# A change to a kernel

A Trainium2 kernel in Tile. Each change is traced through the code before it is run; then its result is given, and at the end why.

## The inputs

From the reference program:

~~~python
D_MODEL = 1024
BATCH = 1
SEQ = 1024
DEPTH = 1
CHUNK = 64
RET_HEADS = 4
RET_QK_DIM = 256
RET_V_DIM = 256
RET_QK = RET_HEADS * RET_QK_DIM
RET_V = RET_HEADS * RET_V_DIM
POOL_WINDOWS = (2, 4, 8, 16)
POOL_GROUPS = 4
POOL_GROUP_DIM = 256
POOL_WIDTH = POOL_GROUPS * POOL_GROUP_DIM
N_BRANCH = 2
IN_WIDTH = 2 * RET_QK + 2 * RET_V + POOL_WIDTH + N_BRANCH * D_MODEL
D_FF = 2816
ROPE_BASE = 10000.0
NORM_EPS = 1e-6
FFN_RES_WEIGHT = 0.5
kernel_name = "hybrid_retention_pool_macaron"
_drawn_inputs = setup_inputs
def setup_inputs(seed: int = 0) -> dict:
    key = jax.random.key(seed)
    ks = jax.random.split(key, 20)
    f32 = jnp.float32
    def nrm(k, shape, fan_in):
        return jax.random.normal(k, shape, f32) * (fan_in ** -0.5)
    def gain(k, shape):
        return 1.0 + 0.02 * jax.random.normal(k, shape, f32)
    return {
        "x": jax.random.normal(ks[0], (BATCH, SEQ, D_MODEL), f32),
        "norm_ffn1": gain(ks[1], (DEPTH, D_MODEL)),
        "ffn1_w_in": nrm(ks[2], (DEPTH, D_MODEL, 2 * D_FF), D_MODEL),
        "ffn1_w_out": nrm(ks[3], (DEPTH, D_FF, D_MODEL), D_FF),
        "norm_mix": gain(ks[4], (DEPTH, D_MODEL)),
        "w_in": nrm(ks[5], (DEPTH, D_MODEL, IN_WIDTH), D_MODEL),
        "gate_bias": 0.02 * jax.random.normal(ks[6], (DEPTH, N_BRANCH, D_MODEL), f32),
        "pool_w": nrm(ks[7], (DEPTH, POOL_GROUPS, POOL_GROUP_DIM, POOL_GROUP_DIM), POOL_GROUP_DIM),
        "pool_scale": gain(ks[8], (DEPTH, POOL_WIDTH)),
        "w_ret_up": nrm(ks[9], (DEPTH, RET_V, D_MODEL), RET_V),
        "w_pool_up": nrm(ks[10], (DEPTH, POOL_WIDTH, D_MODEL), POOL_WIDTH),
        "w_out": nrm(ks[11], (DEPTH, D_MODEL, D_MODEL), D_MODEL),
        "norm_ffn2": gain(ks[12], (DEPTH, D_MODEL)),
        "ffn2_w_in": nrm(ks[13], (DEPTH, D_MODEL, 2 * D_FF), D_MODEL),
        "ffn2_w_out": nrm(ks[14], (DEPTH, D_FF, D_MODEL), D_FF),
        "norm_final": gain(ks[15], (D_MODEL,)),
    }
def setup_inputs(seed=0):
    import zlib
    import numpy as np
    out = dict(_drawn_inputs(seed))
    spreads = {}
    factors = {'norm_ffn1': 5.562,
     'norm_mix': 3.919,
     'gate_bias': 8.0,
     'pool_scale': 20.9,
     'norm_ffn2': 21.38,
     'norm_final': 8.187}
    for name, (base, spread) in spreads.items():
        noise = np.random.default_rng([zlib.crc32(name.encode()), seed]).standard_normal(out[name].shape)
        drawn = base * np.exp(spread * noise) if base else spread * noise
        out[name] = __import__('jax').numpy.asarray(drawn.astype(out[name].dtype))
    for name, factor in factors.items():
        out[name] = (out[name] * factor).astype(out[name].dtype)
    return out
~~~

## The kernel

This version passes the check below. Parts that the changes do not touch are left out, as marked.

~~~python
from collections import deque
from contextlib import ExitStack, nullcontext
from itertools import chain
import numpy as np
import concourse.bass as bass
from concourse import mybir
from concourse._compat import with_exitstack
F32 = mybir.dt.float32
F32R = mybir.dt.float32r
BF16 = mybir.dt.bfloat16
AF = mybir.ActivationFunctionType
ALU = mybir.AluOpType
ADD, SUB, MUL = ALU.add, ALU.subtract, ALU.mult
P = 128
S = 1024
D = 1024
KT = D // P
H = S // 2
DFF = 2816
FT = DFF // P
FH = FT // 2
NH = 4
HD = 256
CHUNK = 64
EPS = 1e-6
V_FFN1, V_MIX, V_FFN2, V_FINAL, V_SCALE, V_B0, V_B1, V_ONE = (i * KT for i in range(8))
NV = 8 * KT
C_ID, C_ONE, C_CNT, C_VDEC, C_DSQ, C_DEC = 0, P, 2 * P, 2 * P + 64, 2 * P + 96, 2 * P + 128
NC = 2 * P + 160
# ... lines 30 to 36 stand in the diff
         "q0 k0 q1 t0 p0 t1 p1 t2 p2 t3 p3 t4 k1 t5 q2 t6 k2 t7 q3 g0 k3 g1 g2 g3".split()]
class Flow:
    def __init__(self):
        self.back, self.rate = deque(), 2
    def run(self, steps):
        ahead = deque()
        for step in chain(steps, [None] * LOOK):
            if step is not None:
                step[0]()
            ahead.append(step)
            if len(ahead) > LOOK:
                done = ahead.popleft()
                if done is not None:
                    done[1]()
                    self.some(self.rate)
    def some(self, n):
        while n and self.back:
            self.back.popleft()()
            n -= 1
    def until(self, ready):
        while not ready():
            self.back.popleft()()
    def add(self, *work):
        self.back.extend(work)
@with_exitstack
def block_kernel(ctx: ExitStack, tc, x, x_tok, vecs, f1_in, f1_out, w_in, w_v, pool_w, w_ret, w_pool, w_o,
                 f2_in, f2_out, gain_row, rope, decay, consts, out):
    nc = tc.nc
    mm = nc.tensor.matmul
    tt = nc.vector.tensor_tensor
    stt = nc.vector.scalar_tensor_tensor
    act = nc.scalar.activation
    copy = nc.scalar.copy
    soon = tc.high_priority
    flow = Flow()
    cp = ctx.enter_context(tc.tile_pool(name="cp", bufs=1))
    sb = ctx.enter_context(tc.tile_pool(name="sb", bufs=1))
    ps = ctx.enter_context(tc.tile_pool(name="ps", bufs=N_PS, space=bass.MemoryType.PSUM))
    dr = ctx.enter_context(tc.tile_pool(name="dr", bufs=1, space=bass.MemoryType.DRAM))
    def mv(name):
        return sb.tile([P, 2, H], F32R, tag="mv", bufs=N_MV, name=name)
    def tl2(name):
        return sb.tile([P, 2, H], F32R, tag="tl", bufs=N_TL, name=name)
    def wt(name):
        return sb.tile([P, 2, 8, P], F32R, tag="wt", bufs=N_WT, name=name)
    def raw(name):
        return sb.tile([P, S], F32, tag="raw", bufs=N_RAW, name=name)
    def tl(name):
        return sb.tile([P, S], F32, tag="tl", bufs=N_TL, name=name)
    def t4(name):
        return sb.tile([P, S], F32, tag="t4", bufs=N_T4, name=name)
    def c2(name):
        return sb.tile([P, H], F32, tag="c2", bufs=N_C2, name=name)
    def bank(name):
        return ps.tile([P, H], F32, tag="ps", name=name)
    def sum_bank(name):
        return ps.tile([P, H], F32, tag="sum", bufs=N_SUM, name=name)
    def load(dst, src):
        nc.sync.dma_start(dst, src)
    def spill(name, n, width=S):
        return [dr.tile([P, width], F32, tag=f"{name}{i}", name=f"{name}{i}") for i in range(n)]
    def half(t, j):
        return t[:, j * H : (j + 1) * H]
    def flat(w, j, n, at=0):
        return w[:, j, at : at + n].rearrange("p a b -> p (a b)")
    def split(hi, lo, src):
        copy(hi, src)
        tt(lo, src, hi.bitcast(F32), SUB)
    def split_scaled(hi, lo, src, by):
        act(hi, src, AF.Copy, scale=by)
        stt(lo, src, by, hi.bitcast(F32), MUL, SUB)
    def operand(src, name):
        m = mv(name)
        split(m[:, 0], m[:, 1], src)
        return m
    def weights(src, name):
        w = wt(name)
        n = src.shape[-1] // P
        split(flat(w, 0, n), flat(w, 1, n), src)
        return w
# ... lines 117 to 120 left out
    def parts(m, at=slice(None)):
# ... lines 122 to 139 left out
    def inverse_root(sums, n, name, by=None):
        m = sums.shape[-1]
        def st(k):
            return sb.tile([P, 8], F32, tag="st", bufs=10, name=f"{name}{k}")[:, :m]
# ... lines 144 to 154 left out
        r = sb.tile([P, 8], F32, tag="rt", bufs=3, name=f"{name}r")[:, :m]
# ... lines 156 to 159 left out
    def token_sums(ssq, tiles, name):
        sums = bank(f"{name}sum")
        for k, j in enumerate(tiles):
# ... lines 163 to 173 left out
    def spread_by_dma(r, name, dst):
# ... lines 175 to 178 left out
        copy(rows, b)
        line = dr.tile([n, P], F32, tag=f"{name}line", name=f"{name}line")
        load(line, rows)
        load(dst, line.rearrange("j p -> (j p)").unsqueeze(0).to_broadcast([P, n * P]))
    class Norm:
        def __init__(self, name):
            self.name, self.ssq, self.seen = name, None, set()
        def square(self, mt, tokens, src):
# ... lines 187 to 192 left out
            else:
                q = c2(f"{self.name}q{mt}_{tokens.start}")[:, : tokens.stop - tokens.start]
                act(q, src, AF.Square)
                tt(dst, dst, q, ADD)
    class Next(Norm):
# ... lines 198 to 208 left out
        def put(self, n, i, src, by=None):
# ... lines 210 to 225 left out
        def t2(self, i):
            R11, R12, R22 = self.tiles[i, 0], self.tiles[i, 1], self.tiles[i + 4, 1]
            t1 = self.t1s[i] = c2(f"{self.name}t1{i}")
            tt(t1, R12, R11, SUB)
# ... lines 230 to 241 left out
        def inner(self, n):
# ... lines 243 to 246 left out
            def less(d, a, b):
                tt(d, a[0], b[0], SUB)
                q = c2(f"{self.name}less{len(self.raws)}")[:, :HD]
                tt(q, a[1], b[1], SUB)
                tt(d, d, q, ADD)
            def less_whole(d, a, t):
                tt(d, a[0], t, SUB)
# ... lines 254 to 268 left out
            if name == "t3":
                for z, (m, sl) in enumerate(form("t3")):
# ... lines 271 to 276 left out
        def t4_(self, i):
            R21, T2 = self.tiles[i + 4, 0], self.tiles[i, 0]
            stt(R21, R21, self.g(i + 4), T2, MUL, SUB)
            self.put("T4", i, R21)
        def work(self, *steps):
            for f in steps:
                for i in range(4):
                    flow.add(lambda f=f, i=i: f(i))
        def stats(self, sums=None):
# ... lines 286 to 291 left out
            flow.add(go)
# ... lines 293 to 300 left out
    def strassen(nx, src, outs, order, inner=False, ready=False):
        t, G = {}, [{} for _ in outs]
        width = len(outs) * H
        tag = outs[0][0]
        def fresh(n):
            return raw(f"{tag}{n}")[:, :width]
# ... lines 307 to 311 left out
        def sums():
            if "S1" in t:
                return
            t["S1"] = fresh("S1")
            tt(t["S1"], t["L21"], t["L22"], ADD)
            t["S3"] = t.pop("L21")
            tt(t["S3"], t["L11"], t["S3"], SUB)
        def s2():
            if "S2" not in t:
                t["S2"] = t.pop("L11")
                tt(t["S2"], t["S1"], t["S2"], SUB)
        def s4():
            s2()
            t["S4"] = t["S2"]
            tt(t["S4"], t["L12"], t["S4"], SUB)
        def prep(n, make=None):
            def go():
# ... lines 329 to 334 left out
                if n == "S2":
                    s2()
                t["w", n] = weights(t[n], f"{tag}w{n}")
# ... lines 338 to 344 left out
        def b1(z):
# ... lines 346 to 349 left out
            with soon():
                copy(g["b"], g["a"])
        def b6(z):
            prod(z, "b", "S2", "T2", False, False)
            with soon():
                copy(u(z, "v"), G[z]["b"])
# ... lines 356 to 359 left out
        def b5(z):
            prod(z, "b", "S1", "T1", False, False)
            G[z]["b5"] = True
            fourth(z)
        def b7(z):
            G[z]["e"] = bank(f"{outs[z][0]}e")
            prod(z, "e", "S3", "T3", True, False)
            with soon():
                copy(u(z, "p7"), G[z]["e"])
# ... lines 369 to 390 left out
        def prep_inner():
# ... lines 392 to 397 left out
            tt(d1, d0, a0, SUB)
            tt(e0, a0, b0, SUB)
            tt(e1, a1, d1, SUB)
            wa, wo = weights(a, f"{tag}wS4"), weights(o, f"{tag}win")
            t["in"] = {"p1": (wa, 0), "p2": (wa, 2), "p4": (wa, 6), "p5": (wo, 0), "p6": (wo, 2), "p7": (wo, 4),
                       "p3": (wo, 6)}
        def small(dst, n, x, start):
            w, k = t["in"][n]
            flow.until(lambda: ("in", x) in nx.M)
            for z, (m, at) in enumerate(nx.M["in", x]):
                mm3(dst, parts(w, k + z), parts(m, at), start and z == 0, z == 1)
        def body_inner():
# ... lines 410 to 413 left out
            with soon():
                copy(ea[:, near], x)
            small(A[:, near], "p2", "x21", False)
            small(y, "p5", "t1", True)
            small(x, "p6", "t2", False)
            with soon():
                copy(ea[:, far], x)
                tt(ea[:, far], y, ea[:, far], ADD)
            small(A[:, far], "p3", "x22", False)
            small(B[:, near], "p4", "t4", False)
            second(0, ea)
            small(x, "p7", "t3", False)
            with soon():
                copy(eb[:, near], x)
# ... lines 428 to 431 left out
        def first_prep():
# ... lines 433 to 435 left out
            t["w", "L11"] = weights(t["L11"], f"{tag}wL11")
        by = [steps(first_prep, b1), steps(prep("S2", sums), b6), steps(prep("S1", sums), b5),
              steps(prep("S3", sums), b7), steps(prep("L12"), b2), None, steps(prep("L22"), b4)]
        by[5] = [(prep_inner, body_inner)] if inner else steps(prep("S4", s4), b3)
        return by
    def in_turn(nx, made, first=range(7), middle=(0, 3, 1, 4, 2, 5, 6), final=(0, 1, 3, 2, 5, 4, 6), apart=0):
        made = list(made)
        for k, p in enumerate(made):
# ... lines 444 to 446 left out
            for z, n in enumerate(order[: 7 - late]):
                if (k + 1, z) == (nx.within, 1):
                    flow.add(*(lambda i=i: nx.inner(i) for i in range(3)))
                yield from by[n]
                if (k + 1, n) == (nx.within, 5):
                    yield none, lambda: flow.add(lambda: nx.inner(3))
# ... lines 453 to 455 left out
    def plain(M, nk, src, name, evac):
        t = {}
        for q in range(0, nk, 4):
            def prep(q=q):
                if q == 0:
                    r = raw(f"{name}raw")
                    load(r[:, : nk * P], src)
                    t["w"] = weights(r[:, : nk * P], f"{name}w")
# ... lines 464 to 478 left out
    def ffn_in(nx, w, ops, name, start=None):
        R, T, B, T4 = ops
        hid = {}
        def group(g):
            gate_up = []
            def evac(which, in0, in1):
# ... lines 485 to 494 left out
                else:
                    copy(dst, in0)
                if tile == 0:
                    flow.add(lambda: tt(dst, dst, half(nx.rms(), j), MUL))
            def end():
# ... lines 500 to 502 left out
                flow.add(lambda: tt(up, up, nx.rms(), MUL), swish, lambda: tt(up, gate, up, MUL))
# ... lines 504 to 507 left out
                lo, hi, e = hid.pop(k), up, {}
                R11, R12, R21, R22 = half(lo, 0), half(lo, 1), half(hi, 0), half(hi, 1)
                def w1():
                    e["n"], e["m"] = t4(f"{name}n{k}"), c2(f"{name}m{k}")
                    tt(half(e["n"], 0), R12, R11, SUB)
                    tt(half(e["n"], 1), R22, R12, SUB)
                    load(B[k], e["n"])
                def w2():
                    tt(R12, R22, half(e["n"], 0), SUB)
                    load(R[k], lo)
                    load(T[k], hi)
                def w3():
                    tt(e["m"], R21, R12, SUB)
                    load(T4[k], e["m"])
                    done.add(k)
                flow.add(w1, w2, w3)
            return f"{name}{g}_", evac, end
        done = ops_done.setdefault(name, set())
        def made(row, groups):
            at = slice(0, S) if len(groups) == 2 else slice(H, S)
            return lambda *how: strassen(nx, [w[row, n, :, at] for n in range(4)], [group(g) for g in groups], *how)
        if not start:
            return in_turn(nx, (made(k, gs) for k, gs in enumerate(SWIGLU)))
        (g, other), *rest = SWIGLU_FIRST
        rows = [made(n + 1, gs) for n, gs in enumerate(rest)]
        return chain(plain_group(nx, start, *group(g)),
# ... lines 534 to 555 left out
    def ffn_out(ops, ready, w, res, name, sink, end, final=None, beside=iter(())):
        R, T, B, T4 = ops
        t, acc = {}, {}
        S1, S2, S3 = {}, {}, {}
        def both(key, k, src):
            if k % 2 == 0:
                t[key] = (tl if key[0] != "L" else raw)(f"{name}{key}{k}")
                n = min(2, FH - k)
                for z in range(n):
                    load(half(t[key], z), src(k + z))
            return half(t[key], k % 2)
        def block(n, k):
            r = raw(f"{name}L{n}{k}")[:, : wide(k)]
            load(r.rearrange("p (k c) -> p k c", c=H), w[n, k : min(k + 2, FH)].rearrange("k p c -> p k c"))
            return r
        def wide(k):
            return min(2, FH - k) * H
        def kept(store, k):
            store[k] = sb.tile([P, S], F32, tag="mv", bufs=N_MV, name=f"{name}s{len(store)}_{k}")[:, : wide(k)]
            return store[k]
        W = {}
        def weights_of(n, k, make):
            if k % 2 == 0:
                W[n] = weights(make(), f"{name}{n}w{k}")
            return W[n], 4 * (k % 2)
        def half_of(n, k, src):
            if k % 2 == 0:
                W[n] = wt(f"{name}{n}w{k}")
            split(flat(W[n], 0, 4, 4 * (k % 2)), flat(W[n], 1, 4, 4 * (k % 2)), src)
            return W[n], 4 * (k % 2)
        def of(t, k):
            return half(t, k % 2)
        def w2(k):
            L12 = block(3, k)
            tt(S2[k], L12, S2[k], SUB)
            return L12
        def p1(k):
            flow.until(lambda: k in ready)
            if k % 2 == 0:
                t["x"] = block(0, k), block(1, k), block(2, k)
                kept(S1, k), kept(S2, k), kept(S3, k)
            r = t["r"] = tl(f"{name}r{k}")
            load(r, R[k])
            if 3 <= k:
                residual(k - 3)
            return half_of("p1", k, of(t["x"][0], k)), half(r, 0)
        def p6(k):
            L11, L21, L22 = (of(b, k) for b in t["x"])
            s1, s2, s3 = (of(s[k - k % 2], k) for s in (S1, S2, S3))
            tt(s1, L21, L22, ADD)
            tt(s2, s1, L11, SUB)
            tt(s3, L11, L21, SUB)
            return half_of("p6", k, s2), half(t["r"], 1)
        def p2(k):
            r = t["r"] = tl(f"{name}q{k}")
            load(half(r, 0), T[k][:, :H])
            load(half(r, 1), B[k][:, H:])
            return weights_of("p2", k, lambda: w2(k)), half(r, 0)
        def p7(k):
            return weights_of("p7", k, lambda: S3[k]), half(t["r"], 1)
        def p5(k):
            return weights_of("p5", k, lambda: S1[k]), both("T1", k, lambda z: B[z][:, :H])
        def p3(k):
            return weights_of("p3", k, lambda: S2[k]), both("R22", k, lambda z: T[z][:, H:])
        def p4(k):
            return weights_of("p4", k, lambda: block(2, k)), both("T4", k, lambda z: T4[z])
        bk = {}
        def step(n, f, k, where, start, after):
            o = {}
            def prep():
                o["w"], X = f(k)
                o["m"] = operand(X, f"{name}{n}m{k}")
            def body():
                if start and k == 0:
                    for i in range(4):
                        bk[where, i] = (sum_bank if where == "b" and i < N_SUM else bank)(f"{name}{n}{where}{i}")
                for i in range(4):
# ... lines 633 to 639 stand in the diff
            if not final:
                return acc[mt][:, tokens]
            j = tokens.start // H
            o = (mt % 2 - j) * H
            return acc[mt // 2, j][:, o + tokens.start : o + tokens.stop]
        def quarter(mt, j):
            return at(mt, slice(j * H, (j + 1) * H))
        def residual(n):
            if not final:
                acc[n] = t4(f"{name}acc{n}")
                load(acc[n], res[n])
                return
            o, j = n // 2, n % 2
            acc[o, j] = t4(f"{name}acc{o}{j}")
            for z in range(2):
                load(half(acc[o, j], z), res[2 * o + z][:, j * H : (j + 1) * H])
        def onto(mt, j, where, i, last=True):
            q = quarter(mt, j)
            with soon():
                stt(q, bk[where, i], 0.5, q, MUL, ADD)
            if last:
                n = HD if final and j == 0 else H
                flow.add(lambda: sink(mt, slice(j * H, j * H + n), q[:, :n]))
        def after1(i):
            h = c2(f"{name}p1{i}")
            with soon():
                act(h, bk["a", i], AF.Copy, scale=0.5)
                tt(quarter(i, 1), quarter(i, 1), h, ADD)
            def rest():
                for j in (1, 0):
                    tt(quarter(i + 4, j), quarter(i + 4, j), h, ADD)
            flow.add(rest)
        def after6(i):
            onto(i, 1, "b", i, False)
        def after2(i):
            onto(i, 0, "a", i)
        def after7(i):
            onto(i + 4, 1, "b", i, False)
            if final:
                q = at(i + 4, final.FAR)
                with soon():
                    stt(q, bk["b", i][:, HD:], 0.5, q, MUL, ADD)
        def after5(i):
            onto(i + 4, 1, "a", i)
        def after3(i):
            onto(i, 1, "a", i)
            if i == 3:
                end(0, acc)
        def after4(i):
            onto(i + 4, 0, "b", i)
            if i == 3:
                end(1, acc)
        flow.rate = 1
        for k in range(FH):
            yield step("p1", p1, k, "a", True, after1)
            yield step("p6", p6, k, "b", True, after6)
        flow.rate = 2
        for k in range(FH):
            yield step("p2", p2, k, "a", False, after2)
            yield step("p7", p7, k, "b", False, after7)
        for k in range(FH):
            yield step("p5", p5, k, "a", True, after5)
        for k in range(FH):
            yield step("p3", p3, k, "a", False, after3)
        if not final:
            for k in range(FH):
                yield step("p4", p4, k, "b", False, after4)
            return
        L, X = {}, {}
        def near(k):
            def prep():
                l = both("L22", k, lambda z: w[2, z])
                r = both("T4", k, lambda z: T4[z])
                L[k], X[k] = (operand(v, f"{name}p4{n}{k}") for v, n in ((l, "w"), (r, "m")))
            def body():
                flow.rate = 1
                for i in range(4):
                    mm3(bk["b", i][:, :HD], parts(L[k], slice(i * P, (i + 1) * P)), parts(X[k], slice(0, HD)), False,
                        k == FH - 1)
                    if k == FH - 1:
                        q = at(i + 4, slice(0, HD))
                        with soon():
                            stt(q, bk["b", i][:, :HD], 0.5, q, MUL, ADD)
                        flow.add(lambda i=i, q=q: sink(i + 4, slice(0, HD), q))
                        if i == 3:
                            end(1, acc)
                if k in turns:
                    mt, z = turns[k]
                    final.turn(mt, z, [at(mt + i, slice(HD + z * P, HD + (z + 1) * P)) for i in range(4)])
            return prep, body
        turns = {2: (0, 0), 3: (0, 1), 5: (4, 0), 6: (4, 1)}
        banks = {}
        def far(z, ks):
            def body():
                flow.rate = 4
                if z not in banks:
                    banks[z] = sum_bank(f"{name}far{z}")
                for k in ks:
                    x = parts(X[k], slice(HD + z * P, HD + (z + 1) * P))
                    for n, (i, j) in enumerate(((0, 0), (0, 1), (1, 0))):
                        mm(banks[z], x[i], L[k][:, j], start=k == 0 and n == 0, stop=k == FH - 1 and n == 2,
                           skip_group_check=True)
                if k == FH - 1:
                    final.rows(z, banks[z])
            return none, body
        for k in range(FH):
            yield near(k)
        for z in range(2):
            for n in range(0, FH, 3):
                yield far(z, range(n, min(n + 3, FH)))
    first = Next("n1", V_FFN1, within=3)
    xt = {mt: t4(f"x{mt}") for mt in range(KT)}
    ra, rb = raw("ra"), raw("rb")
    lead = half(ra, 0), half(ra, 1), half(rb, 0), half(rb, 1)
    def quarters(j, mts):
        for mt in mts:
            first.tiles[mt, j] = half(xt[mt], j)
            load(first.tiles[mt, j], x[mt, :, j * H : (j + 1) * H])
    load(lead[0], f1_in[0, 0, :, :H])
    quarters(0, range(4))
    load(lead[2], f1_in[0, 1, :, :H])
    load(lead[1], f1_in[0, 3, :, :H])
    quarters(0, range(4, 8))
    load(lead[3], f1_in[0, 2, :, :H])
    quarters(1, range(4))
    quarters(1, range(4, 8))
    load(cst, consts)
    first.work(first.r11, first.r21, first.r12, first.r22, first.p22, first.t2, first.t1, first.t3, first.t4_)
    x_sums = sb.tile([P, 8], F32, tag="ss", bufs=2, name="x_sums")
    def x_square(t):
        r = tl(f"xs{t}")
        load(r, x_tok[t])
        act(r, r, AF.Square, accum_out=x_sums[:, t : t + 1])
    for t in range(8):
        flow.add(lambda t=t: x_square(t))
    first.stats(x_sums)
    ops1 = spill("r", FH), spill("t", FH), spill("b", FH), spill("m", FH, H)
    h1, h2 = spill("h1", KT), spill("h2", KT)
    qs, ks, vs, gs, pooled = (spill(n, KT) for n in ("q", "k", "v", "g", "p"))
    gates = spill("gt", 2 * KT)
    pm, ret = spill("pm", KT), spill("ret", KT)
    def ffn1():
        for n, step in enumerate(ffn_in(first, f1_in, ops1, "a", lead)):
# ... lines 783 to 789 stand in the diff
            if part == 0:
                nx.work(nx.r11, nx.r22, nx.t2, nx.t1, nx.t3, nx.p22)
            else:
                nx.work(nx.r21, nx.t4_)
                nx.stats()
        return end
    end1 = end_of(mix)
    tab, stored = {}, set()
    def await_stored(*names):
        flow.until(lambda: stored.issuperset(names))
    def rotary_tables():
        for n, z in (("cos", 0), ("sin", 1)):
            tab[n] = t4(n)
            load(tab[n], rope[z])
            tt(tab[n], tab[n], mix.rms(), MUL)
    def project(kind, n):
        name = f"{kind}{n}"
        pair = []
        scaled = kind in "gpt"
        def evac(which, in0, in1):
            if not pair:
                pair.extend((t4(f"{name}A"), t4(f"{name}B")))
            tile, j = which
            dst = half(pair[tile], j)
            if in1 is None:
                if scaled:
                    tt(dst, in0, half(mix.rms(), j), MUL)
                else:
                    copy(dst, in0)
                return
            tt(dst, in0, in1, ADD)
            if scaled:
                tt(dst, dst, half(mix.rms(), j), MUL)
        def rotate(j):
            t = {}
            def a():
                if not tab:
                    rotary_tables()
                t["b"], t["c"] = c2(f"{name}b{j}"), c2(f"{name}c{j}")
                t["A"], t["B"] = (half(z, j) for z in pair)
                t["cos"], t["sin"] = half(tab["cos"], j), half(tab["sin"], j)
                tt(t["b"], t["B"], t["sin"], MUL)
                tt(t["c"], t["A"], t["sin"], MUL)
            def b():
                tt(t["A"], t["A"], t["cos"], MUL)
                tt(t["A"], t["A"], t["b"], SUB)
            def c():
                tt(t["B"], t["B"], t["cos"], MUL)
                tt(t["B"], t["B"], t["c"], ADD)
            return a, b, c
        def keep(dst):
            for i, z in enumerate(pair):
                load(dst[2 * n + i], z)
            stored.add(name)
        def swish(i):
            act(pair[i], pair[i], AF.Silu)
            load(gs[2 * n + i], pair[i])
            if i:
                stored.add(name)
        def gate(i):
            z, mt = pair[i], 2 * n + i
            act(z, z, AF.Sigmoid, bias=vec[:, V_B0 + mt : V_B0 + mt + 1])
            load(gates[mt], z)
            if i:
                stored.add(name)
        def window(i):
            win = 2 << n
            t = {}
            def double(step):
                s = t.get("s", pair[i])
                o = t["s"] = t4(f"{name}s{i}_{step}")
                tt(o[:, step:], s[:, step:], s[:, : S - step], ADD)
                copy(o[:, :step], s[:, :step])
            def mean():
                z, s = pair[i], t["s"]
                edge = sb.tile([P, 16], F32, tag="edge", bufs=2, name=f"{name}e{i}")
                tt(edge, s[:, :16], cst[:, C_CNT + 16 * n : C_CNT + 16 * n + 16], MUL)
                tt(edge, edge, z[:, :16], SUB)
                stt(s, s, 1.0 / win, z, MUL, SUB)
                copy(s[:, :16], edge)
                load(pooled[2 * n + i], s)
                if i:
                    stored.add(name)
            return *(lambda b=b: double(1 << b) for b in range(n + 1)), mean
        def end():
            if kind in "qk":
                flow.add(*rotate(0), *rotate(1), lambda: keep(qs if kind == "q" else ks))
            elif kind == "p":
                flow.add(*window(0), *window(1))
            else:
                f = swish if kind == "g" else gate
                flow.add(lambda: f(0), lambda: f(1))
        return name, evac, end
    def values(order, inner):
        L11, L21, L22, L12 = range(4)
        raws, w, b, U = {}, {}, {}, {}
        def block(n, h):
            r = raw(f"v_{n}{h}_{len(w)}")
# ... lines 888 to 894 left out
        def p6(h):
            l21, l22 = block(L21, h), block(L22, h)
            tt(l21, l21, l22, ADD)
            raws["S1", h] = l21
            tt(raws["a", h], l21, raws["a", h], SUB)
            return raws["a", h]
        def p5(h):
            return raws.pop(("S1", h))
        def p3(h):
# ... lines 904 to 906 left out
            tt(l12, l12, s2, SUB)
            return l12
        def p7(h):
            l11, l21 = block(L11, h), block(L21, h)
            tt(l11, l11, l21, SUB)
            return l11
        def p4(h):
# ... lines 914 to 927 left out
        def keep(o, j, key, t):
# ... lines 929 to 931 left out
            if t == 3:
                stored.update(f"v{2 * o + z}{j}" for z in range(2))
                if (o, j) == (0, 0):
                    flow.add(units[0].loads, units[0].operands, pools[0][0])
                if (o, j) == (0, 1):
                    flow.add(pools[1][0], pools[2][0])
        def u1(t):
            copy(of("U1", t), b["a"][t])
        def c11(t):
            copy(of("C11", t), b["a"][t])
            flow.add(lambda: keep(0, 0, "C11", t))
        def onto(dst, where, src, *out):
            def go(t):
                tt(of(dst, t), b[where][t], of(src, t), ADD)
                if out:
                    flow.add(lambda: keep(*out, dst, t))
            return go
        def product(name, form, where, start, after):
            def prep(h):
                w[name, h] = weights(name(h), f"vw{len(w)}")
# ... lines 952 to 966 left out
        return dict(zip(order, (product(p1, "R11", "a", True, u1),
                                product(p2, "R21", "a", False, c11),
                                product(p6, "T2", "x", True, onto("U2", "x", "U1")),
                                product(p5, "T1", "x", False, onto("U4", "x", "U1")),
                                product(p3, "R22", "x", False, onto("U1", "x", "U1", 0, 1)),
                                product(p7, "T3", "y", True, onto("U4", "y", "U4", 1, 1)),
                                product(p4, "T4", "y", False, onto("U2", "y", "U2", 1, 0)))))
    def projections():
# ... lines 975 to 978 left out
        for n, step in enumerate(in_turn(mix, [*made, values])):
# ... lines 980 to 984 left out
        flow.rate = 2
    M = {}
    def pool(n):
        Mg, w = {}, []
        def prep():
# ... lines 990 to 996 left out
            w.append(weights(r, f"pw{n}"))
# ... lines 998 to 1011 left out
    def pool_up():
        for mt in range(KT):
            def evac(dst, mt=mt):
                gt = raw(f"pg{mt}")
# ... lines 1016 to 1021 left out
    def fillers():
        for n, (prep, body) in enumerate(pools):
            yield prep if n == 3 else none, body
        yield from pool_up()
# ... lines 1026 to 1030 left out
    class Unit:
# ... lines 1032 to 1034 left out
        def loads(self):
# ... lines 1036 to 1044 left out
            if self.nh == 0:
                self.dec = sb.tile([P, H], F32, tag="dec", bufs=1, name=f"dec{self.h}")
                load(self.dec, decay[self.h])
                self.ss = sb.tile([P, 8], F32, tag="ss", bufs=2, name=f"ss{self.h}")
                self.vs = sb.tile([P, 8], F32, tag="vs", bufs=2, name=f"vs{self.h}")
# ... lines 1050 to 1055 left out
        def scores(self):
            a, b = bank(f"sa{self.name}"), bank(f"sb{self.name}")
# ... lines 1058 to 1074 left out
            with soon():
                copy(low_cb, two[:, :, 1])
                tt(own_cb, two[:, :, 0], low_cb, ADD)
                tt(own_cb, own_cb, own, MUL)
            self.sa = sb.tile([P, 2, H], F32R, tag="t4", bufs=N_T4, name=f"sma{self.name}")
            self.sb = sb.tile([P, 2, HD], F32R, tag="c2", bufs=N_C2, name=f"smb{self.name}")
            split(self.sa[:, 0], self.sa[:, 1], ca)
            split(self.sb[:, 0], self.sb[:, 1], cb[:, :HD])
# ... lines 1083 to 1098 left out
                    for i in range(2):
                        o = (2 * z + t) * P
                        nc.tensor.transpose(b[:, t * HD + i * P : t * HD + (i + 1) * P],
                                            half(self.src["k"], i)[:, o : o + P], ident)
                split(m[:, 0], m[:, 1], b)
                self.kt.append(m)
        def cell(self, b, t):
            return b[:, t * HD : (t + 1) * HD]
        def span(self, z, state, states):
            ob = bank(f"ob{self.name}{z}")
            for j, t, m, o in ((0, 0, self.sa, 2 * z * P), (0, 1, self.sa, 2 * z * P + P), (1, 1, self.sb, z * P)):
                mm3(self.cell(ob, t), parts(m, slice(o, o + P)), parts(self.V[z], slice(j * HD, (j + 1) * HD)),
                    j == 0 and t == 0, j == t and state is None)
            if state is not None:
                for t in range(2):
                    o = (2 * z + t) * P
                    for i in range(2):
                        mm3(self.cell(ob, t), parts(self.Q[i], slice(o, o + P)),
                            parts(state, slice(i * HD, (i + 1) * HD)), False, i == 1)
            last = self.nh == 1 and z == 1
            if not last:
                begun = state is not None
                for i in range(2):
                    for j in range(2):
                        o = j * HD + i * P
                        mm3(self.cell(states, i), parts(self.kt[z], slice(o, o + P)),
                            parts(self.V[z], slice(j * HD, (j + 1) * HD)), not begun and i == 0 and j == 0, j == 1)
                state = sb.tile([P, 2, H], F32R, tag="t4", bufs=N_T4, name=f"state{self.name}{z}")
                split(state[:, 0], state[:, 1], states)
            if z == 0:
                self.O[self.nh] = t4(f"o{self.name}")
            o = self.O[self.nh]
            copy(half(o, z), ob)
            for t in range(2):
                junk = c2(f"junk{self.name}{z}{t}")
                act(junk[:, :HD], o[:, z * H + t * HD : z * H + (t + 1) * HD], AF.Square,
                    accum_out=col(self.ss, 4 * self.nh + 2 * z + t))
            return state
        def first(self, before):
            if self.nh == 0:
                self.states, state = sum_bank(f"st{self.h}"), None
            else:
                self.states, state = before.states, before.state
            self.state = self.span(0, state, self.states)
        def second(self):
            self.state = self.span(1, self.state, self.states)
            if self.nh == 1:
                r = inverse_root(self.ss, HD, f"ir{self.h}", (head(C_DSQ, self.h), head(C_DEC, self.h)))
                for nh in range(2):
                    for t in range(4):
                        sl = self.O[nh][:, t * HD : (t + 1) * HD]
                        act(sl, sl, AF.Copy, scale=col(r, 4 * nh + t))
        def finish(self, last=False):
            for i in range(2):
                await_stored(f"g{self.h}")
                g = (tl if last else t4)(f"rg{self.h}{i}")
                load(g, gs[2 * self.h + i])
                for nh in range(2):
                    b = bank(f"ot{self.h}{nh}{i}")
                    for t in range(4):
                        o = t * HD + i * P
                        nc.tensor.transpose(b[:, t * P : (t + 1) * P], self.O[nh][:, o : o + P], ident)
                    tt(half(g, nh), b, half(g, nh), MUL)
                if last:
                    up.tiles.update({(2 * self.h + i, j): half(g, j) for j in range(2)})
                else:
                    load(ret[2 * self.h + i], g)
    o_forms = [{n: dr.tile([P, 2, 8, P], F32, tag=f"of{k}{n}", name=f"of{k}{n}")
                for n in ("L11", "S2", "S1", "S3", "L12", "S4", "L22")} for k in range(2)]
    def out_weights(k):
        t = {}
        def block(n):
            r = raw(f"o{k}{n}_{len(t)}")
            t[len(t)] = r
# ... lines 1173 to 1179 stand in the diff
            t["S"] = block(1)
            tt(t["S"], t["S"], block(2), ADD)
            keep("S1", t["S"])
        def s2():
            tt(t["S"], t["S"], block(0), SUB)
            keep("S2", t["S"])
        def s4():
            tt(t["S"], block(3), t["S"], SUB)
            keep("S4", t["S"])
        def s3():
            r = block(0)
            tt(r, r, block(1), SUB)
            keep("S3", r)
        def l12():
            keep("L12", block(3))
        def l22():
            keep("L22", block(2))
        return l11, l12, s3, s1, s2, s4, l22
    units = [Unit(h, nh) for h in range(NH) for nh in range(2)]
    up = Next("ru", V_ONE, within=0)
    def take():
        for kt in range(6):
            r = t4(f"ret{kt}")
            load(r, ret[kt])
# ... lines 1204 to 1210 stand in the diff
                if f is not None:
                    yield f
        def first(n):
            if n + 1 < len(units):
                after = units[n + 1]
                if after.nh == 1:
                    after.follow(units[n])
                after.operands()
            units[n].first(units[n - 1])
        def turned(n):
            units[n].turned()
            if n + 1 < len(units):
                units[n + 1].loads()
        yield none, units[0].scores
        yield from fill()
        yield none, lambda: turned(0)
        yield from fill()
        for n, u in enumerate(units):
            yield none, lambda n=n: first(n)
            if n == 0:
                yield from fill()
            if n + 1 < len(units):
                yield none, units[n + 1].scores
# ... lines 1234 to 1239 stand in the diff
                yield none, lambda n=n: turned(n + 1)
            yield from fill(2 if n < 2 else 1)
        yield none, take
        yield from fill(2)
        yield none, lambda: units[-1].finish(True)
        yield none, lambda: up.work(up.r22, up.t2, up.t1, up.t3, up.r21, up.p22, up.t4_)
        yield from fill(2 * KT)
    mg = Next("mg", V_ONE, within=0)
    def group(i):
        pair, G, done = [], {}, []
        name = f"ru{i}"
        order = [(1, 1), (0, 0), (0, 1), (1, 0)] if i < 2 else [(0, 0), (1, 1), (1, 0), (0, 1)]
        def gate(which):
            z, j = which
            mt = i + 4 * z
            g = G[which] = tl(f"rg{mt}{j}")
            load(half(g, 0), half(gates[mt], j))
            load(half(g, 1), half(pm[mt], j))
        def evac(which, in0, in1):
            if not pair:
                pair.extend((t4(f"{name}A"), t4(f"{name}B")))
                gate(which)
            n = order.index(which)
            if n < 3:
                gate(order[n + 1])
            z, j = which
            dst, g = half(pair[z], j), G[which]
            mg.tiles[i + 4 * z, j] = dst
            if in1 is None:
                tt(dst, in0, half(g, 0), MUL)
            else:
                tt(dst, in0, in1, ADD)
                flow.add(lambda: tt(dst, dst, half(g, 0), MUL))
            flow.add(lambda: tt(dst, dst, half(g, 1), ADD))
            done.append(which)
            forms = {(0, 0): [mg.r11], (1, 1): [mg.p22], (1, 0): [mg.r21]}.get(which, [])
            if which != (1, 0) and len({(0, 0), (0, 1), (1, 1)}.intersection(done)) == 3:
                forms += [mg.t2, mg.t3, mg.t1]
            if len(done) == 4:
                forms += [mg.t4_]
            flow.add(*(lambda f=f: f(i) for f in forms))
        return name, evac, none
    def output(i):
        pair = []
        name = f"wo{i}"
        def begun():
            if not pair:
                pair.extend(t4(f"{name}{z}") for z in range(2))
                for z in range(2):
                    load(pair[z], h1[i + 4 * z])
        def evac(which, in0, in1):
            begun()
            z, j = which
            mt, dst = i + 4 * z, half(pair[z], j)
            tt(dst, in0, dst, ADD)
            if in1 is not None:
                flow.add(lambda: tt(dst, dst, in1, ADD))
            flow.add(lambda: ffn2.quarter(mt, slice(j * H, (j + 1) * H), dst))
            if (z, j) == (0, 0):
                flow.add(lambda: ffn2.r11(i))
            if (z, j) == (1, 1):
                flow.add(lambda: ffn2.r22(i))
            if (z, j) == (0, 1):
                flow.add(lambda: ffn2.t2(i), lambda: ffn2.t1(i))
        def end():
            if i == 3:
                ffn2.work(ffn2.t3)
                ffn2.stats()
                ffn2.work(ffn2.r21, ffn2.p22, ffn2.t4_)
        return name, evac, end
    def merge():
        flow.rate = 4
        yield from in_turn(up, (lambda *how, n=n: strassen(up, [w_ret[n, k] for k in range(4)], [group(2 * n), group(2 * n + 1)], *how)
                                for n in range(2)), middle=(0, 3, 1, 4, 2, 6, 5), final=(0, 3, 1, 4, 2, 6, 5), apart=2)
        yield from in_turn(mg, (lambda *how, n=n: strassen(mg, o_forms[n], [output(2 * n), output(2 * n + 1)], *how, ready=True)
# ... lines 1315 to 1317 left out
    class Last(Norm):
# ... lines 1319 to 1325 left out
        def tile(self, name):
            return sb.tile([P, S], F32, tag="mv", bufs=N_MV, name=f"{self.name}{name}")
        def small(self, name):
            return sb.tile([P, 8], F32, tag="st", bufs=10, name=f"{self.name}{name}")[:, :1]
        def turn(self, first, z, tiles):
# ... lines 1331 to 1335 left out
            for i, t in enumerate(tiles):
                nc.tensor.transpose(b[:, i * P : (i + 1) * P], t, ident)
            if first:
                self.before[z] = c2(f"{self.name}before{z}")
                copy(self.before[z], b)
                return
            junk = c2(f"{self.name}junk{z}")
            s = self.sums[z] = sb.tile([P, 8], F32, tag="far", bufs=2, name=f"far{z}")
# ... lines 1344 to 1359 left out
        def root(self, sums, name, plus=None):
            m = sums.shape[-1]
            def st(k):
                return sb.tile([P, 8], F32, tag="st", bufs=10, name=f"{name}{k}")[:, :m]
# ... lines 1364 to 1369 left out
            r = sb.tile([P, 8], F32, tag="rt", bufs=3, name=f"{name}r")[:, :m]
            stt(r, t, -3.0, r1, ADD, MUL)
            return r
        def end(self, part, acc):
            tokens = (slice(H, S), slice(0, HD))[part]
# ... lines 1375 to 1388 left out
            flow.add(stats)
            if part:
                flow.add(*self.late)
    fin = Last("n4")
    def second():
        for n, step in enumerate(ffn_in(ffn2, f2_in, ops2, "c")):
            flow.rate = 1 if n < 14 else 2
            yield step
    flow.run(chain(ffn1(), projections(), retention(), merge(), second(),
                   ffn_out(ops2, ops_done.setdefault("c", set()), f2_out, h2, "d", fin.quarter, fin.end, fin)))
    flow.some(-1)
def tables():
# ... lines 1401 to 1403 left out
    ang = (np.arange(S, dtype=f)[None, :] * inv[:, None]).astype(f)
# ... lines 1405 to 1408 left out
    same, later = c // CHUNK == m // CHUNK, c // CHUNK > m // CHUNK
# ... lines 1410 to 1415 left out
        at = C_CNT + 16 * w
        consts[:, at : at + 16] = 1.0 / np.minimum(np.arange(16) + 1.0, 2.0 * 2**w)
    n = np.arange(P)[:, None] + P * np.arange(8)[None, :] - H
    for h, g in enumerate(lg):
        at = 8 * h
# ... lines 1421 to 1424 left out
def lay_out(i):
# ... lines 1426 to 1430 left out
        at = ((0, 0), (1, 0), (1, 1), (0, 1))
        return np.stack([np.stack([np.concatenate([t[g[o], :, i] for g in groups[n : n + 2]], axis=1) for o, i in at])
                         for n in range(0, len(groups), 2)])
    def columns(w):
        t = w.reshape(2, 2, 2, P, 2, H)
        at = ((0, 0), (1, 0), (1, 1), (0, 1))
        return np.stack([t[i, :, :, :, o].transpose(0, 2, 1, 3).reshape(2, P, S) for o, i in at])
# ... lines 1438 to 1447 left out
    return {
        "x": np.asarray(i["x"]).reshape(S, D).T.reshape(KT, P, S),
# ... lines 1450 to 1466 left out
def kernel(**inputs):
# ... lines 1468 to 1473 left out
    args.append(nc.dram_tensor("out_0", (KT, P, S), F32, kind="ExternalOutput").ap())
# ... lines 1475 to 1477 left out
    o = r.results[0]["out_0"].reshape(D, S)
    out = o.T.copy()
    out[HD:H] = o[:, HD:H].reshape(HD, D)
    return out.reshape(1, S, D)
~~~

## The check

Each version is built for the chip and then run in the instruction-level simulator with its race detector on. The run must end, and the outputs must be finite and agree with the reference within bounds. A version can fail by a data race, a semaphore race, a deadlock, NaN or inf, wrong values, a read of memory that it has not written, or a refusal by the build. The simulator fills memory that was never written with NaN and refuses most reads of bytes that still belong to an earlier tile. Tile gives a tile its slot at its first write; tiles of one tag take their slots in the order in which the code first writes them, while other ready work may be reordered; a deadlock over slots is found when the kernel is built.

## Change 1, to the kernel above

~~~diff
--- before.py
+++ after.py
@@ -30,7 +30,7 @@
 N_PS, N_SUM = 6, 2
 N_MV, N_T4, N_RAW, N_WT, N_TL, N_C2 = 28, 9, 5, 3, 3, 6
 LOOK = 4
-BESIDE = ('p5', 'p3')
+BESIDE = [('p5', 8), ('p5', 10), ('p3', 0), ('p3', 2), ('p3', 4), ('p3', 6), ('p3', 8)]
 SWIGLU = [(k, k + FH) for k in range(FH)]
 SWIGLU_FIRST = [(0, FH + 1), (FH, 1)] + SWIGLU[2:]
 ORDER = [(o[0], int(o[1])) for o in
@@ -633,7 +633,7 @@
                     mm3(bk[where, i], parts(o["w"][0], o["w"][1] + i), parts(o["m"]), start and k == 0, k == FH - 1)
                     if k == FH - 1:
                         after(i)
-                if n in BESIDE:
+                if (n, k) in BESIDE:
                     flow.add(*(f for _, f in zip(range(1), beside)))
             return prep, body
         def at(mt, tokens):
@@ -783,7 +783,7 @@
             flow.rate = 1 if n < 40 else 2
             yield step
         yield from ffn_out(ops1, ops_done["a"], f1_out, x, "b", mix.quarter, end1,
-                           beside=chain(out_weights(0), out_weights(1)))
+                           beside=iter(out_weights(0)))
     mix = Next("n2", V_MIX, h1)
     def end_of(nx):
         def end(part, acc):
@@ -1173,7 +1173,14 @@
             load(r, w_o[k, n])
             return r
         def keep(n, r):
-            load(o_forms[k][n], weights(r, f"ow{k}{n}").bitcast(F32))
+            hi = sb.tile([P, S], F32R, tag="raw", bufs=N_RAW, name=f"oh{k}{n}")
+            lo = r
+            if n in ("S1", "S2"):
+                lo = raw(f"ol{k}{n}")
+            copy(hi, r)
+            tt(lo.bitcast(F32R), r, hi.bitcast(F32), SUB)
+            for j, v in enumerate((hi.bitcast(F32), lo)):
+                load(o_forms[k][n][:, j].rearrange("p a b -> p (a b)"), v)
         def l11():
             keep("L11", block(0))
         def s1():
@@ -1204,7 +1211,7 @@
             up.tiles.update({(kt, j): half(r, j) for j in range(2)})
         up.work(up.r11)
     def retention():
-        filler = fillers()
+        filler, coming = fillers(), iter(out_weights(1))
         def fill(n=1):
             for _ in range(n):
                 f = next(filler, None)
@@ -1234,6 +1241,8 @@
             yield none, u.second
             if n == 0:
                 yield from fill()
+            if n:
+                flow.add(*(f for _, f in zip(range(1), coming)))
             if u.nh == 0 and n:
                 yield none, units[n - 1].finish
             if n + 1 < len(units):
~~~

### Trace

1. The diff, in order:
   - `BESIDE` becomes seven (product, k) pairs.
   - The test in `step`'s `body` becomes `(n, k) in BESIDE`.
   - `beside` carries only `out_weights(0)`.
   - `keep` drops its `wt` tile. It takes `hi` (and for S1 and S2 also `lo`) from tag `raw`, 5 slots of [128, 1024] fp32, and stores two planes into `o_forms[k][n]` in DRAM.
   - `retention` makes `coming` from `out_weights(1)`.
   - `if n:` queues one item per unit.

2. Are all forms of k=0 queued? `FH` is 11, so k runs 0..10, and ("p5", 8), ("p5", 10) and ("p3", 0), 2, 4, 6, 8 all occur. That is seven hits. `return l11, l12, s3, s1, s2, s4, l22` has seven items. `zip(range(1), beside)` asks the range first, so its second trip stops before drawing from `beside`, and nothing is dropped. The second `ffn_out` call uses the empty default. Closed.

3. Are all forms of k=1 queued? `units` has 8 entries, and `if n:` holds for n=1..7, giving seven draws: l11 at n=1, l12 at 2, s3 at 3, s1 at 4, s2 at 5, s4 at 6, l22 at 7. The count matches.

4. Who writes `o_forms[1]` before its read in `merge`? The `flow.add` runs when the generator reaches that line. `take`, yielded after the unit loop, is what calls `up.work(up.r11)` once its body runs. `Flow.back` is first in, first out, so all seven items stand ahead of every `up` form. The `up` products need those forms, so the items have run before the later `mg` products are prepared, even with `LOOK = 4`. The DRAM tiles are Tile's own, so store and later load are ordered by tracked dependencies. For k=0 the writes lie a whole phase earlier. The reader's load is left out, but it takes the same tile under the same name.

5. Layout of the stores. Before, `load(o_forms[k][n], weights(...).bitcast(F32))` wrote plane 0 = hi and plane 1 = lo, with `flat(w, j, n)` mapping [P, 8, 128] to [P, 1024]. Now `o_forms[k][n][:, j].rearrange("p a b -> p (a b)")` is a contiguous run of 1024 per partition with j=0 for `hi` and j=1 for `lo`. The bytes and their order are equal. Source and destination are both F32, so this sync-issued DMA makes no cast; the Trainium skill's DMA page ties casting to GpSimd-issued DMAs.

6. Does writing `lo` over `r` damage something?
   - `copy(hi, r)` reads `r` on ScalarE. `tt(lo.bitcast(F32R), r, hi.bitcast(F32), SUB)` reads `hi`, so it follows the copy.
   - Its output and first input are the same addresses with the same steps. The Trainium skill's VectorE page warns of overlap in the two-port modes and states that `tensor_tensor` never enters them. Each element is read before its own result comes back, so an exact overlay is sound.
   - L11, L12, L22 and S3 each use a fresh `block(...)`; `s2` and `s3` load block 0 again rather than reuse L11's tile.
   - `t["S"]` is needed after S1 (by `s2`) and after S2 (by `s4`), which is exactly `if n in ("S1", "S2")`. After S4 nothing reads it.
   The values match those of `split`.

7. Operand rules. `hi` is [128, 1024] F32R, 4096 bytes, the same as `raw`'s F32 tiles, so the tag's slot size and the SBUF total do not grow. ScalarE writes SBUF; VectorE takes two SBUF inputs, both starting at partition 0. The names `oh{k}{n}`, `ol{k}{n}` and `o{k}{n}_{len(t)}` do not repeat, since `t` only grows.

8. Can five `raw` slots deadlock in `ffn_out`?
   - In `s1` the first writes are S, block 2, `hi`, `lo`. Block 2 dies at the ADD, so the necessary live set is S, `hi`, `lo`: three.
   - In `s2` it is S with block 0, then S, `hi`, `lo`: three.
   - In `s4` it is S with block 3, then S with `hi`: two.
   - Stores of `hi` and `lo` take no further slot and are issued at once.
   Other holders: `t["x"]` holds three raws during p1/p6 only. p5 and p3 read `S1`/`S2` from tag `mv` and operands from `tl`.

9. Timing of that backlog at rate 2. After the p5 k=10 body the queue holds four sinks and l12; two are popped. p3 k=0 adds s3 and pops two; p3 k=1 pops l12 and s3. Then s1, s2 and s4 run right after p3 k=2, 4 and 6. The body of p3 k=6 runs after the prep of p3 k=10, so s4 is finished before p4's first `block(2, 0)`. That block is in any case consumed at once by `weights`. No outside raw is live while S is held. Closed for k=0.

10. The same in `retention`: S is held from about unit 4 to unit 6, with fillers between. A pool's `r` goes straight into `weights`; `plain` does the same with its `r`. `gt = raw(f"pg{mt}")` is one tile per output tile, and its remaining accesses are left out. With S, `hi` and `lo` as three, two outside tiles still fit. The tags in `Unit.loads` are also left out; nothing printed puts them on `raw`. The long-lived raws of `strassen` come only after `take`, two `fill` calls, `finish` and the last `up.work`, by which time s4 and l22 have been popped. The printed lines show no cycle, though this place has the least margin.

11. Neighbours: the removed `weights` freed pressure on `wt` (3 slots), and no wait was written by hand, so none is lost. No PSUM bank or semaphore is touched by hand. Tile issues the waits for the new ACT, DVE and DMA accesses.

12. Weighing: counts, layout, order and the in-place write all close. The riskiest new access is `hi`/`lo` on tag `raw` while `t["S"]` is held across units 4 to 6. It closes on the immediate stores in `keep` and on the short life of every other printed `raw` there; a small risk stays with the left-out lines of `Unit.loads` and `pool_up`. The forecast is a pass, with a slot deadlock as the likeliest alternative.

Verdict before the run: it passes the check (chance of passing: 80 in 100).

### Result

The version passed the check.

## Why change 1 passed

A near version deadlocked:

~~~text
DeadlockException: Deadlock detected!
Tile dec1_9875 (needed by I-9876, InstDMACopy from kernel.py::95) is waiting for a slot of tag 'dec' of pool 'sb' (bufs=1); all of that tag's slots are held by dec0_9201.
Tile q0S1_5252 (needed by I-5253, InstTensorTensor from kernel.py::316) is waiting for a slot of tag 'raw' of pool 'sb' (bufs=5); all of that tag's slots are held by o01_4_4936, q0L11_5205, q0L12_5211, q0L21_5207, q0L22_5209.
If the tiles on a line above must be live at the same time, raise bufs= for their tag or give some of them another tag.
  line 1484, in kernel: with tile.TileContext(nc) as tc:
~~~

From that version to this one:

~~~diff
--- before.py
+++ after.py
@@ -31,5 +31,5 @@
 N_MV, N_T4, N_RAW, N_WT, N_TL, N_C2 = 28, 9, 5, 3, 3, 6
 LOOK = 4
-BESIDE = [('p3', k) for k in (1, 3, 5, 7, 9)] + [('p4', k) for k in (1, 3)]
+BESIDE = [('p5', 8), ('p5', 10), ('p3', 0), ('p3', 2), ('p3', 4), ('p3', 6), ('p3', 8)]
 SWIGLU = [(k, k + FH) for k in range(FH)]
 SWIGLU_FIRST = [(0, FH + 1), (FH, 1)] + SWIGLU[2:]
~~~

The change could most easily have broken on tag `raw`, which has five slots. `s1` takes one with `t["S"] = block(1)` and the tile stays live until `s4`. What keeps this safe is the order of `flow.back`, which is first in, first out.

In the passing version `BESIDE` queues `s1`, `s2` and `s4` at p3 k=2, 4 and 6 and `l22` at k=8. All of them precede `after3(3)` at k=10, whose `end(0, acc)` adds `nx.work(nx.r11, nx.r22, nx.t2, nx.t1, nx.t3, nx.p22)`, six forms times four.

The near version queued `s4` at p4 k=1, behind four sinks and those 24 items. At two pops a step, starting at p3 k=10, that is 14 steps. With `LOOK = 4` the first preparations of `q0` run alongside the bodies of p4 k=7 and 9, before `s4` is written.

The message shows the result: `o01_4_4936` is S (`block(1)` with `len(t)` equal to 4), `q0L11`, `q0L12`, `q0L21` and `q0L22` hold the other four slots, and `q0S1` needs a sixth. `s4`, the last to read S, first needs a `raw` tile of its own (`block(3)`), whose first write stands after that of `q0S1` in the code, so nothing can free a slot. The `dec1` line is likely a consequence. The rule comes from the code and the message.

On a chip. No chip run of this version is shown, and a pass in the simulator leaves that open.

The trace in hindsight. The forecast was right. Step 9 decided it: its pops, recounted, put `s1`, `s2` and `s4` right after the bodies of p3 k=2, 4 and 6, so S is free before the next phase's `raw` tiles. It did not name the items that `end(0, acc)` adds at p3 k=10, and step 12 put the main risk at the units instead.

Step 10 is false in "two `fill` calls, `finish`": one call, `fill(2)`, stands between `take` and that `finish`. Steps 4 and 10 rested on left-out lines, among them `Unit.loads` and `pool_up`; the pass settles that no slot cycle arises there.

To carry over. When work in a first-in, first-out backlog holds a pool slot from one item to a later one, count the items queued between them at the drain rate and compare with the look-ahead preparations that take the same tag.
